# A change to a kernel

A Trainium2 kernel in raw Bass. Each change is traced through the code before it is run; then its result is given, and at the end why.

## The inputs

From the reference program:

~~~python
D_MODEL = 1024
BATCH = 1
SEQ = 512
DEPTH = 1
D_MIX = D_MODEL
N_DN_HEADS = 4
DN_HEAD_DIM = 128
D_DN = N_DN_HEADS * DN_HEAD_DIM
CONV_K = 4
CHUNK = 64
POOL_WINDOWS = (2, 4, 8, 16)
N_POOL_GROUPS = len(POOL_WINDOWS)
D_POOL = D_MIX - D_DN
POOL_GROUP_DIM = D_POOL // N_POOL_GROUPS
D_IN_PROJ = 4 * D_DN + 2 * N_DN_HEADS + D_POOL
SPLITS = (3 * D_DN, 4 * D_DN, 4 * D_DN + N_DN_HEADS, 4 * D_DN + 2 * N_DN_HEADS)
N_EXPERTS = 32
TOP_K = 4
D_EXPERT = D_MODEL
SWIGLU_LIMIT = 7.0
SWIGLU_ALPHA = 1.702
MOE_BLOCK = 256
RMS_EPS = 1e-6
L2_EPS = 1e-6
kernel_name = 'hybrid_deltanet_pool_moe_block'
_drawn_inputs = setup_inputs
def setup_inputs(seed: int = 0) -> dict:
    key = jax.random.key(seed)
    ks = jax.random.split(key, 18)
    L = DEPTH
    f32 = jnp.float32
    def nrm(k, shape, scale):
        return jax.random.normal(k, shape, f32) * scale
    x = nrm(ks[0], (BATCH, SEQ, D_MODEL), 1.0)
    attn_norm_w = 1.0 + nrm(ks[1], (L, D_MODEL), 0.02)
    w_in = nrm(ks[2], (L, D_MODEL, D_IN_PROJ), D_MODEL ** -0.5)
    conv_w = nrm(ks[3], (L, CONV_K, 3 * D_DN), CONV_K ** -0.5)
    a_log = jnp.log(jax.random.uniform(ks[4], (L, N_DN_HEADS), f32, 1.0, 16.0))
    dt = jnp.exp(jax.random.uniform(ks[5], (L, N_DN_HEADS), f32, math.log(1e-3), math.log(1e-1)))
    dt_bias = dt + jnp.log(-jnp.expm1(-dt))
    dn_norm_w = 1.0 + nrm(ks[6], (L, DN_HEAD_DIM), 0.02)
    pool_w = nrm(ks[7], (L, N_POOL_GROUPS, POOL_GROUP_DIM, POOL_GROUP_DIM), POOL_GROUP_DIM ** -0.5)
    pool_scale = 1.0 + nrm(ks[8], (L, D_POOL), 0.1)
    w_out = nrm(ks[9], (L, D_MIX, D_MODEL), D_MIX ** -0.5)
    ffn_norm_w = 1.0 + nrm(ks[10], (L, D_MODEL), 0.02)
    w_router = nrm(ks[11], (L, D_MODEL, N_EXPERTS), D_MODEL ** -0.5)
    b_router = nrm(ks[12], (L, N_EXPERTS), 0.01)
    w_gate_up = nrm(ks[13], (L, N_EXPERTS, D_MODEL, 2 * D_EXPERT), D_MODEL ** -0.5)
    b_gate_up = nrm(ks[14], (L, N_EXPERTS, 2 * D_EXPERT), 0.01)
    w_down = nrm(ks[15], (L, N_EXPERTS, D_EXPERT, D_MODEL), D_EXPERT ** -0.5)
    b_down = nrm(ks[16], (L, N_EXPERTS, D_MODEL), 0.01)
    final_norm_w = 1.0 + nrm(ks[17], (D_MODEL,), 0.02)
    return {'x': x, 'attn_norm_w': attn_norm_w, 'w_in': w_in, 'conv_w': conv_w,
            'a_log': a_log, 'dt_bias': dt_bias, 'dn_norm_w': dn_norm_w,
            'pool_w': pool_w, 'pool_scale': pool_scale, 'w_out': w_out,
            'ffn_norm_w': ffn_norm_w, 'w_router': w_router, 'b_router': b_router,
            'w_gate_up': w_gate_up, 'b_gate_up': b_gate_up, 'w_down': w_down,
            'b_down': b_down, 'final_norm_w': final_norm_w}
def setup_inputs(seed=0):
    import zlib
    import numpy as np
    out = dict(_drawn_inputs(seed))
    spreads = {}
    factors = {'b_gate_up': 8.0, 'b_down': 8.0, 'final_norm_w': 2.871}
    for name, (base, spread) in spreads.items():
        noise = np.random.default_rng([zlib.crc32(name.encode()), seed]).standard_normal(out[name].shape)
        drawn = base * np.exp(spread * noise) if base else spread * noise
        out[name] = __import__('jax').numpy.asarray(drawn.astype(out[name].dtype))
    for name, factor in factors.items():
        out[name] = (out[name] * factor).astype(out[name].dtype)
    return out
~~~

## The kernel

This version passes the check below. Parts that the changes do not touch are left out, as marked.

~~~python
import math
from contextlib import ExitStack
import concourse.bass as bass
from concourse import mybir
F32, I32, U32, BF16 = mybir.dt.float32, mybir.dt.int32, mybir.dt.uint32, mybir.dt.bfloat16
ALU, ACT, AX = mybir.AluOpType, mybir.ActivationFunctionType, mybir.AxisListType
P = 128
D = 1024
T = 512
TB = T // P
KD = D // P
H = 4
CONV = 4
CH = 64
NCH = T // CH
# ... lines 16 to 19 left out
E, TOPK = 32, 4
SLOTS = 32
Q = P // SLOTS
QD = D // Q
MAXB = T * TOPK // SLOTS + E
# ... lines 25 to 27 left out
OOB = 4096.0
UNIT = 2 * D
NGU = KD
NU = KD + KD // 2
RING = 20
AHEAD = 4
EARLY = 2
def moe_block(nc, x, attn_norm_w, w_in, conv_w, a_log, dt_bias, dn_norm_w, pool_w, pool_scale, w_out,
              ffn_norm_w, w_router, b_router, w_gate_up, b_gate_up, w_down, b_down, final_norm_w,
              out, pair_rows, x1_rows):
    ctx = ExitStack()
    with ctx:
        def sb(name, shape, dt=F32):
            return ctx.enter_context(nc.sbuf_tensor(name, shape, dt))
        def sem(name):
            return ctx.enter_context(nc.semaphore(name))
        ring = sb("ring", [P, RING * UNIT])
        late = ring[:, EARLY * UNIT:]
# ... lines 46 to 55 left out
        qkv = room(0, NQKV, T)
        qs, ks, vs = qkv[:, 0:H], qkv[:, H:2 * H], qkv[:, 2 * H:]
        UU = room(2048, NC, P)
        WT = room(4096, NC, 2, CH)
        zs = room(6144, H, T)
        win = room(8192, 3, KD * 256).rearrange("p n (k c) -> p n k c", k=KD)
        h2 = room(8192, TB, D)
        junk = room(14400, D)
        GUM, NG, BI, AT, TM, YM = [room(14336 + 1024 * i, NC, CH) for i in range(6)]
        KKD, TRv = YM, YM
        sqq = room(20480, H, T)
        VTOK = room(20480, NC, P)
        wout = room(14336, KD, D)
        pbuf = room(22528, 4, PAD + T)
        KTOK = room(24640, NC, P)
        cbuf = [room(26688 + 512 * i, T) for i in range(2)]
        ba_part = room(27904, T)
        osq = room(27904, P)
        h2T = room(24576, KD, T)
        braw = ring[:, UNIT:UNIT + 768]
        bias_part = ring[:, UNIT + 768:UNIT + 1920].rearrange("p (n c) -> p n c", n=3)
        QKT = ring[:, UNIT:UNIT + 1024].rearrange("p (c f) -> p c f", c=NC)
        STs = ring[:, UNIT + 1024:UNIT + 1536].rearrange("p (a b d) -> p a b d", a=2, b=2)
        DIAG = ring[:, UNIT + 1536:2 * UNIT].rearrange("p (c f) -> p c f", c=4)
        X0, HOMES = 16, 18
        xs = ring[:, X0 * UNIT:HOMES * UNIT].rearrange("p (b d) -> p b d", b=TB)
        taken = [HOMES * UNIT]
        def early(*dims, dt=F32):
            n = math.prod(dims) // (2 if dt == BF16 else 1)
            v = ring[:, taken[0]:taken[0] + n]
            taken[0] += n
            assert taken[0] <= RING * UNIT
            v = v if dt == F32 else v.bitcast(dt)
            names = "abc"[:len(dims)]
            return v if len(dims) == 1 else v.rearrange(f"p ({' '.join(names)}) -> p {' '.join(names)}",
                                                        **dict(zip(names, dims)))
        hbuf = sb("hbuf", [P, KD * T])
        hT = hbuf[:, :].rearrange("p (k t) -> p k t", k=KD)
        cat = sb("cat", [P, KD * T])
        catT = cat[:, :].rearrange("p (k t) -> p k t", k=KD)
        xdiag = cat[:, 0:TB * P].rearrange("p (b i) -> p b i", b=TB)
        DX = cat[:, 0:1024].rearrange("p (c f) -> p c f", c=NC)
        TRk = DX
        TR = cat[:, 1024:2048].rearrange("p (c f) -> p c f", c=NC)
        lg_part = cat[:, 1536:2048]
        aux = sb("aux", [P, 2304])
# ... lines 102 to 106 left out
        h2p = [v.bitcast(BF16).rearrange("p (b d) -> p b d", b=TB) for v in (
            hbuf[:, 0:TB * D // 2], hbuf[:, TB * D // 2:], aux[:, 0:TB * D // 2])]
        cst = early(8, P)
        ident, ones, same, lowS, causal, later, first, second = [cst[:, i, :] for i in range(8)]
        E3 = sb("E3", [96, SLOTS], BF16)
        iotas = room(27712, 3, CH).bitcast(I32)
        iotaf = sb("iotaf", [P, T + SLOTS])
# ... lines 114 to 116 left out
        pcol = sb("pcol", [P, 61])
        NANW, NCV, NDN, NPS = 0, 8, 56, 57
        sm = sb("sm", [P, 48])
        epsc = sb("epsc", [P, 2])
# ... lines 121 to 130 left out
        bch = sb("bch", [P, 2, 2])
        bcr = sb("bcr", [P, 2 * H + E])
        shared = early(2 * (PAD + T))
        pool_t = shared[:, :].rearrange("p (a b) -> p a b", a=2)
        fnw = shared[:, 0:D]
        bias3 = cat[0:96, 0:3 * D // 2].bitcast(BF16)
# ... lines 137 to 140 left out
        tk = early(4, TB, TOPK)
        oh, ohw = [cat[:, a:a + 512].rearrange("p (b e k) -> p b e k", b=TB, e=E) for a in (2560, 3072)]
        maskf = cat[:, 3712:3840].rearrange("p (b e) -> p b e", b=TB)
        chn = cat[:, 3584:3712].rearrange("p (b e) -> p b e", b=TB)
        nbi = early(E, dt=I32)
# ... lines 146 to 149 left out
        rank = sb("rank", [P, TB, E])
        gi = early(TB, E, 2)
        tab = sb("tab", [1, 3 * E + 1 + 2 * P], I32)
        USED, VISIT = E + 1 + 2 * P, 2 * E + 1 + 2 * P
        key = cat[:, 2336:2400].rearrange("p (n e) -> p n e", n=2)
        kcol = early(4)
        pml = cat[:, 2048:2304].rearrange("p (n c) -> p n c", n=2)
        hot = cat[:, 1536:1792].bitcast(BF16).rearrange("p (b q s) -> p b q s", b=TB, q=Q)
        gip = sb("gip", [P, TB, E, 6], BF16)
        gie = sb("gie", [P, TB, 6], BF16)
        selu = sb("selu", [96, SLOTS], BF16)
        seld = sb("seld", [96, SLOTS], BF16)
        xgT = cat[:, 2304:2560]
        gc, sg, uc, act_, actT = [cat[:, a:a + 256].rearrange("p (n c) -> p n c", n=2)
# ... lines 164 to 170 stand in the diff
        def bank(b, a=None):
            v = ps[:, b, :]
            return v.rearrange("p (a b) -> p a b", a=a) if a else v
        def gu_bank(half):
            return (0, 3)[half]
        def quarter(v, q, half):
            return v.rearrange("p s (j r) -> p s j r", r=P)[:, :, 4 * half:4 * half + 4, SLOTS * q:SLOTS * (q + 1)]
        def bc(v, n, at):
            return v.unsqueeze(at).to_broadcast([*v.shape[:at], n, *v.shape[at:]])
        x_in = [sem(f"x_in{i}") for i in range(TB)]
        par_in, wba_in, bc_in, pool_router_in, fnw_in, wout_in, braw_in = [sem(n) for n in (
            "par_in", "wba_in", "bc_in", "pool_router_in", "fnw_in", "wout_in", "braw_in")]
        win_in = [sem(f"win_in{i}") for i in range(3)]
        slot_in = [sem(f"slot_in{i}") for i in range(RING)]
# ... lines 185 to 192 stand in the diff
            "gin_ok", "gexp_in", "gln_in", "g_ok", "gcum_ps", "gcs_ok", "gex_ok", "spread_ok")]
        prep_ps, ktok_ps, vtok_ps = [sem(n) for n in (
            "prep_ps", "ktok_ps", "vtok_ps")]
        dx_ok, dexp_ok, nk_ok, rt_ok, rr_ok, ktok_ok, tr0_ok, tm_ok = [sem(n) for n in (
            "dx_ok", "dexp_ok", "nk_ok", "rt_ok", "rr_ok", "ktok_ok", "tr0_ok", "tm_ok")]
        qkt_ok, sqq_ok, nq_ok, vtok_ok, y_ps, ym_ok, tr_ps, tr_ok, trkv_ok = [sem(n) for n in (
            "qkt_ok", "sqq_ok", "nq_ok", "vtok_ok", "y_ps", "ym_ok", "tr_ps", "tr_ok", "trkv_ok")]
        u_ps, u_ok, w_ps, w_ok, kdn_ok, ws_ps, vn_ok, su_ps, st_ok, o_ps, o_ok = [sem(n) for n in (
            "u_ps", "u_ok", "w_ps", "w_ok", "kdn_ok", "ws_ps", "vn_ok", "su_ps", "st_ok", "o_ps", "o_ok")]
        intra_ok, osq_ok, oms_ok, ort_ok, diag_ok, dtr_ps, cat_ok = [sem(n) for n in (
# ... lines 203 to 205 left out
        pool_ps, pooled_ok, op_ps, x1_ok, s2_ok, h2_ok, h2t_ps, h2t_lo, lg_ps = [sem(n) for n in (
            "pool_ps", "pooled_ok", "op_ps", "x1_ok", "s2_ok", "h2_ok", "h2t_ps", "h2t_lo", "lg_ps")]
        top_ok, texp_ok, mask_ok, rank_ps, ebc_ok, tab_ps, tab_ok = [sem(n) for n in (
            "top_ok", "texp_ok", "mask_ok", "rank_ps", "ebc_ok", "tab_ps", "tab_ok")]
        info_step, slot_ok, seld_ok, sel_step, hot_ok, gat_ps, idx_ps, gu_half, xgt_ok = [sem(n) for n in (
            "info_step", "slot_ok", "seld_ok", "sel_step", "hot_ok", "gat_ps", "idx_ps", "gu_half", "xgt_ok")]
        gub_used, w_used, gc_ok, uc_step, sg_ok, act_ok, actt_ok, dnb_used, ys_ok, scattered, rowi_ok = [sem(n) for n in (
            "gub_used", "w_used", "gc_ok", "uc_step", "sg_ok", "act_ok", "actt_ok", "dnb_used", "ys_ok",
            "scattered", "rowi_ok")]
        fin_sum, fin_sq, fin_rt, fin_o, stored, act_step = [sem(n) for n in (
# ... lines 216 to 222 stand in the diff
                n[0] += 1
                ins.then_inc(s, 1)
                eng.wait_ge(s, start + n[0])
            link.n = n
            return link
        def unit_src(e, u):
            if u < NGU:
                return w_gate_up[0, bass.ds(e, 1), u * P:(u + 1) * P, :].rearrange("a p c -> (a p) c")
            c = 2 * (u - NGU)
            return w_down[0, bass.ds(e, 1), c * P:(c + 2) * P, :].rearrange("a (c p) n -> p (a c) n", c=2)
        def unit_dst(slot, u):
            v = ring[:, slot * UNIT:(slot + 1) * UNIT]
            return v if u < NGU else v.rearrange("p (c n) -> p c n", c=2)
        def slot_of(j, u):
            return (NU * j + u) % RING, (NU * j + u) // RING
        block = ctx.enter_context(nc.Block())
# ... lines 239 to 245 stand in the diff
            return ps[:, b:b + 2, :].rearrange("p a (c f) -> p (a c) f", f=f)
        def group(a):
            return slice(NC // 2 * a, NC // 2 * (a + 1))
        def colb(v, n):
            return bc(v, n, 2)
        def mask(v, n):
            return bc(v, n, 1)
        @block.sync
        def _(sp):
            for b in range(TB):
                sp.dma_start(xs[:, b, :], x[0, b * P:(b + 1) * P, :]).then_inc(x_in[b], 16)
            w_in_v = w_in[0].rearrange("(k p) c -> p k c", p=P)
            pieces = (H * P, H * P + 256, 0, 256, 2 * H * P, 2 * H * P + 256, C_P, C_P + 256, C_Z, C_Z + 256)
            def load_piece(n):
                sp.dma_start(win[:, n % 3], w_in_v[:, :, bass.ds(pieces[n], 256)]).then_inc(win_in[n % 3], 16)
# ... lines 261 to 272 left out
                sp.dma_start(unit_dst(slot, u), unit_src(e, u)).then_inc(slot_in[slot], 16)
            load_unit(0, 0, 0)
            sp.wait_ge(proj_ps, 2)
            load_piece(3)
            sp.wait_ge(bias_ok, 1)
# ... lines 278 to 286 stand in the diff
            load_unit(0, 8, 8)
            sp.wait_ge(pool_mix, 4)
            sp.dma_start(fnw, ffn_norm_w.to_broadcast([P, D])).then_inc(fnw_in, 16)
            load_unit(1, 1, 13)
            sp.wait_ge(ws_ps, NCH - 1)
# ... lines 292 to 298 left out
            load_unit(0, 5, 5)
            sp.wait_ge(op_ps, 2 * TB)
            sp.wait_ge(bias_out, 6 * 16)
            sp.dma_start(cat[0:96, 0:1024], bias_rows[0].rearrange("(r c) -> r c", r=96)).then_inc(bias_home, 16)
            sp.dma_start(cat[0:96, 1024:1536], bias_rows[1].rearrange("(r c) -> r c", r=96)).then_inc(bias_home, 16)
# ... lines 304 to 309 stand in the diff
                load_unit(n // NU, n % NU, n)
            sp.wait_ge(h2p_ok, 3 * TB)
            for n in (6, 7):
                load_unit(n // NU, n % NU, n)
            sp.wait_ge(stored, 16)
            for n in range(X0, HOMES):
                load_unit(n // NU, n % NU, n)
            sp.wait_ge(tab_ok, 1)
            sp.wait_ge(gi_ok, 1)
            for n in range(HOMES, RING):
                load_unit(n // NU, n % NU, n)
            def refill(e):
                used = sp.value_load(tab[0:1, e + USED:e + USED + 1], min_val=0, max_val=MAXB * NU)
                following = {ne: sp.value_load(tab[0:1, VISIT + e + ne:VISIT + e + ne + 1], min_val=0, max_val=E - 1)
                             for ne in (1, 2) if e + ne < E}
                for u in range(NU):
                    n = NU * e + u + RING
                    if n >= NU * E:
                        continue
                    landed = n - AHEAD
                    sp.wait_ge(w_used, used + (u + 1))
                    sp.wait_ge(slot_in[landed % RING], (landed // RING + 1) * 16)
# ... lines 332 to 348 stand in the diff
            G = nc.gpsimd
            link = chain(pool, pool_step)
            imprecise = dict(allow_small_or_imprecise_dtypes=True)
            G.iota(iotas[:, 0, :], pattern=[[1, CH]], base=0, channel_multiplier=0).then_inc(iota_ok, 1)
            G.iota(iotas[:, 1, :], pattern=[[0, CH]], base=0, channel_multiplier=1).then_inc(iota_ok, 1)
            G.iota(iotaf[:, :], pattern=[[1, T + SLOTS]], base=0, channel_multiplier=0, **imprecise).then_inc(iota_ok, 1)
            G.iota(rowbase[:, :], pattern=[[TOPK * P, TB]], base=-int(OOB), channel_multiplier=TOPK,
                   **imprecise).then_inc(iota_ok, 1)
            G.iota(pidx[:, :], pattern=[[0, 1]], base=0, channel_multiplier=1, **imprecise).then_inc(iota_ok, 1)
            G.memset(epsc[:, 0:1], RMS_EPS).then_inc(const_ok, 1)
            G.memset(epsc[:, 1:2], L2_EPS).then_inc(const_ok, 1)
# ... lines 360 to 367 left out
            G.affine_select(out=ident, in_=ident, compare_op=ALU.not_equal, fill=1.0, base=0,
                            pattern=[[-1, P]], channel_multiplier=1).then_inc(const_ok, 1)
            for dst, src, cmp, up in ((lowS, ones, ALU.is_gt, 1), (causal, same, ALU.is_ge, 1), (later, same, ALU.is_gt, -1)):
                G.affine_select(out=dst, in_=src, compare_op=cmp, fill=0.0, base=0,
                                pattern=[[up, P]], channel_multiplier=-up).then_inc(const_ok, 1)
            for q in range(Q):
                r = slice(SLOTS * q, SLOTS * (q + 1))
                link(G.memset(S4[r, :], 0.0))
                ins = G.affine_select(out=S4[r, :], in_=S4[r, :], compare_op=ALU.not_equal, fill=1.0, base=0,
                                      pattern=[[-1, SLOTS]], channel_multiplier=1)
                if q < Q - 1:
                    link(ins)
                else:
                    ins.then_inc(const_ok, 1)
            for g in range(3):
                link(G.memset(E3[32 * g:32 * g + 32, :], 0.0))
                link(G.affine_select(out=E3[32 * g:32 * g + 32, :], in_=E3[32 * g:32 * g + 32, :],
                                     compare_op=ALU.not_equal, fill=1.0, base=0, pattern=[[-1, SLOTS]],
                                     channel_multiplier=1))
            pool.wait_ge(const_ok, 6)
            link(G.tensor_copy(cstb[:, 0, :], lowS))
            link(G.tensor_copy(cstb[:, 1, :], ones))
            for q in range(Q):
# ... lines 391 to 396 stand in the diff
                ins = G.tensor_copy(pieces[:, n, :], braw)
                if n < 2:
                    link(ins)
                    link(G.tensor_tensor(braw, braw, pieces[:, n, :], ALU.subtract))
                else:
                    ins.then_inc(bias_ok, 1)
            pool.wait_ge(lvl_ok, 1)
            pool.wait_ge(g_ok, 1)
            G.tensor_tensor(GUM, mask(cz, NC), colb(gt[:, 8], CH), ALU.mult).then_inc(spread_ok, 1)
            pool.wait_ge(gcs_ok, 1)
# ... lines 407 to 412 stand in the diff
                while s < w:
                    dst = pool_t[:, i % 2]
                    link(G.tensor_tensor(dst[:, PAD:], src[:, PAD:], src[:, PAD - s:PAD + T - s], ALU.add))
                    src, s, i = dst, 2 * s, i + 1
# ... lines 417 to 435 left out
            over_choices(bc(bc(iotaf[:, 0:TOPK], E, 1), TB, 1), chn)
            link(G.tensor_tensor(gi[:, :, :, 1], maskb[:, :, :], bc(rowbase[:, :], E, 2), ALU.mult))
            link(G.tensor_tensor(gi[:, :, :, 1], gi[:, :, :, 1], chn, ALU.add))
            pool.wait_ge(top_ok, 2)
            over_choices(bc(tk[:, 3], E, 2), gi[:, :, :, 0])
            for n in range(3):
                ins = G.tensor_copy(gip[:, :, :, 2 * n:2 * n + 2], gi[:, :, :, :])
                if n < 2:
                    link(ins)
                    link(G.tensor_tensor(gi[:, :, :, :], gi[:, :, :, :], gip[:, :, :, 2 * n:2 * n + 2], ALU.subtract))
# ... lines 446 to 462 stand in the diff
            link = chain(act, act_step)
            def row(v):
                return v.rearrange("p a t -> p (a t)")
            def param(row, n, src):
                act.dma_start(prow[row:row + n, :], src).then_inc(par_in, 16)
            param(NANW, KD, attn_norm_w.rearrange("l (k p) -> (l k) p", p=P))
# ... lines 469 to 471 left out
            act.wait_ge(const_ok, 2)
            link(A(sm[:, 8:9], epsc[:, 0:1], ACT.Sqrt))
            for b in range(TB):
                act.wait_ge(x_in[b], 16)
                link(A(junk, xs[:, b, :], ACT.Square, accum_out=sm[:, b:b + 1]))
                A(sm[:, 4 + b:5 + b], sm[:, b:b + 1], ACT.Sqrt, scale=1.0 / D, bias=epsc[:, 0:1]).then_inc(std_ok, 1)
            act.wait_ge(pcol_ok, 1)
            for k in range(2, KD):
                act.wait_ge(xt_ps, k + 1)
                A(hT[:, k, :], bank(k if k < KD - 1 else 2), ACT.Copy, scale=pcol[:, NANW + k:NANW + k + 1]).then_inc(hraw_ok, 1)
            def tap(m):
                n = tap_of(m)
                act.wait_ge(proj_ps, m + 1)
                A(cbuf[m % 2], bank(m % 2), ACT.Copy,
                  scale=pcol[:, NCV + n_conv * NQKV + n:NCV + n_conv * NQKV + n + 1]).then_inc(tap_ok, 1)
            def silu(m):
                act.wait_ge(conv_ok, m + 1)
                A(qkv[:, tap_of(m), :], cbuf[m % 2], ACT.Silu).then_inc(silu_ok, 1)
            def keep_pool(g):
                act.wait_ge(proj_ps, NQKV + g + 1)
                A(pbuf[:, g, PAD:], bank((NQKV + g) % 2), ACT.Copy).then_inc(silu_ok, 1)
            def silu_z(h):
                act.wait_ge(proj_ps, NQKV + H + h + 1)
                A(zs[:, h, :], bank((NQKV + H + h) % 2), ACT.Silu).then_inc(silu_ok, 1)
            def keep_k_tokens(a):
                act.wait_ge(ktok_ps, a + 1)
                for i in range(2):
                    c = NC // 2 * a + 4 * i
                    A(KTOK[:, c:c + 4], bank(6 + i, 4), ACT.Copy).then_inc(ktok_ok, 1)
            def keep_v_tokens(a):
                act.wait_ge(vtok_ps, a + 1)
                for i in range(2):
                    c = NC // 2 * a + 4 * i
                    A(VTOK[:, c:c + 4], bank(6 + i, 4), ACT.Copy).then_inc(vtok_ok, 1)
            def keep_inverse(s, a):
                act.wait_ge(tr_ps, 2 * s + a + 1)
                A(TR[:, group(a)], bank(3 + 2 * a, 8), ACT.Copy, scale=-1.0).then_inc(tr_ok, 1)
            def keep_u(a):
                act.wait_ge(u_ps, a + 1)
                for i in range(2):
                    c = NC // 2 * a + 4 * i
                    A(UU[:, c:c + 4], bank((2, 6)[a] + i, 4), ACT.Copy).then_inc(u_ok, 1)
            def keep_w(a):
                act.wait_ge(w_ps, a + 1)
                for hh in range(2):
                    A(WT[:, group(a), hh, :], bank(4 + hh, 8), ACT.Copy).then_inc(w_ok, 1)
            def squares_o(n):
                act.wait_ge(o_ok, n + 1)
                for c in (2 * n, 2 * n + 1):
                    ins = A(osq, UU[:, c, :], ACT.Square, accum_out=so[:, 0, c:c + 1])
                    if c == 2 * n:
                        link(ins)
                    else:
                        ins.then_inc(osq_ok, 1)
                        act.wait_ge(osq_ok, n + 1)
            def keep_intra(n):
                act.wait_ge(o_ps, n + 1)
                A(UU[:, 2 * n:2 * n + 2], bank(7, 4)[:, 2:4], ACT.Copy).then_inc(intra_ok, 1)
            def root_o(b):
                act.wait_ge(oms_ok, b + 1)
                A(so[:, 2, 4 * b:4 * b + 4], so[:, 1, 4 * b:4 * b + 4], ACT.Sqrt).then_inc(ort_ok, 1)
            def keep_pooled(g):
                act.wait_ge(pool_ps, g + 1)
                A(catT[:, H + g, :], bank(5), ACT.Copy, scale=pcol[:, NPS + g:NPS + g + 1]).then_inc(pooled_ok, 1)
# ... lines 536 to 538 left out
            A(gt[:, 2], gt[:, 1], ACT.Exp).then_inc(gexp_in, 1)
            A(gt[:, 3], gt[:, 10], ACT.Exp, scale=-1.0).then_inc(gexp_in, 1)
            A(gt[:, 4, 0:2], bch[:, 1], ACT.Exp).then_inc(gexp_in, 1)
# ... lines 542 to 544 left out
            A(gt[:, 6], gt[:, 5], ACT.Ln).then_inc(gexp_in, 1)
# ... lines 546 to 550 left out
            A(gex[:, :, :], gcs[:, :, :], ACT.Exp).then_inc(gex_ok, 1)
            tap(4)
            silu(4)
            for a in range(2):
                act.wait_ge(dx_ok, a + 1)
                A(DX[:, group(a)], DX[:, group(a)], ACT.Exp).then_inc(dexp_ok, 1)
            tap(5)
            act.wait_ge(nk_ok, 1)
            A(nk[:, 1], nk[:, 0], ACT.Sqrt, bias=epsc[:, 1:2]).then_inc(rt_ok, 1)
# ... lines 560 to 567 left out
            for h in range(H):
                A(sqq[:, h], qs[:, h], ACT.Square).then_inc(sqq_ok, 1)
# ... lines 570 to 622 left out
            for b in range(TB):
# ... lines 624 to 626 left out
                link(A(ps[:, 2:4, :].rearrange("p a b -> p (a b)"), xs[:, b, :], ACT.Square, accum_out=sm[:, 20 + b:21 + b]))
                A(sm[:, 24 + b:25 + b], sm[:, 20 + b:21 + b], ACT.Sqrt, scale=1.0 / D, bias=epsc[:, 0:1]).then_inc(s2_ok, 1)
            for b in range(TB):
                act.wait_ge(h2_ok, b + 1)
                A(h2p[0][:, b, :], h2[:, b, :], ACT.Copy).then_inc(h2p_ok, 1)
                act.wait_ge(h2t_ps, 2 * b + 2)
                A(h2T[:, 4:8, b * P:(b + 1) * P], bank(5 + 2 * (b % 2), 4), ACT.Copy).then_inc(h2t_hi, 1)
            for b in range(TB):
                act.wait_ge(less_ok, b + 1)
                A(h2p[1][:, b, :], h2[:, b, :], ACT.Copy).then_inc(h2p_ok, 1)
            act.wait_ge(top_ok, 1)
            A(tk[:, 1], tk[:, 2], ACT.Exp).then_inc(texp_ok, 1)
            for b in range(TB):
                act.wait_ge(less_ok, TB + b + 1)
                A(h2p[2][:, b, :], h2[:, b, :], ACT.Copy).then_inc(h2p_ok, 1)
            act.wait_ge(tab_ok, 1)
            blocks = act.value_load(tab[0:1, E:E + 1], min_val=E, max_val=MAXB)
            def activate(g):
                for half in range(2):
                    act.wait_ge(gc_ok, 2 * g + (half + 1))
                    A(sg[:, half], gc[:, half], ACT.Sigmoid, scale=ALPHA).then_inc(sg_ok, 1)
                act.wait_ge(w_used, g * NU + NU)
                act.wait_ge(slot_ok, g + 1)
                act.wait_ge(scattered, g * 16)
# ... lines 651 to 660 stand in the diff
        def _(dve):
            V = nc.vector
            link = chain(dve, dve_step)
            def step(ins, s, count):
                ins.then_inc(s, 1)
                dve.wait_ge(s, count)
# ... lines 667 to 685 left out
            def rstd_diagonal(b):
                dve.wait_ge(const_ok, 3)
                dve.wait_ge(std_ok, b + 1)
                link(V.reciprocal(sm[:, 8 + b:9 + b], sm[:, 4 + b:5 + b]))
                V.tensor_scalar(xdiag[:, b, :], ident, sm[:, 8 + b:9 + b], None, ALU.mult).then_inc(xdiag_ok, 1)
            rstd_diagonal(0)
            rstd_diagonal(1)
            dve.wait_ge(pcol_ps, 1)
            step(V.tensor_copy(pcol[:, :], ps[:, 7, 0:61]), pcol_ok, 1)
# ... lines 695 to 701 stand in the diff
                if k >= 2:
                    dve.wait_ge(hraw_ok, k - 1)
                V.tensor_tensor(hT[:, k, :], hT[:, k, :], bank(7), ALU.mult).then_inc(ht_ok, 1)
            def turned(a):
                V.transpose(TM[:, group(a)].rearrange("p c f -> p (c f)"),
# ... lines 707 to 710 left out
            def conv(m):
                t, n = cbuf[m % 2], tap_of(m)
                dve.wait_ge(tap_ok, m + 1)
                for j in range(1, CONV):
                    at = NCV + (n_conv - j) * NQKV + n
                    ins = V.scalar_tensor_tensor(out=t[:, j:], in0=bank(m % 2)[:, 0:T - j], scalar=pcol[:, at:at + 1],
                                                 in1=t[:, j:], op0=ALU.mult, op1=ALU.add)
                    if j < n_conv:
                        link(ins)
                    else:
                        ins.then_inc(conv_ok, 1)
# ... lines 722 to 727 left out
            dve.wait_ge(part_ps, 1)
            V.tensor_copy(ba_part, bank(6)).then_inc(part_ok, 1)
# ... lines 730 to 733 left out
            step(V.reciprocal(icnt[:, :], icnt[:, :]), lvl_ok, 1)
# ... lines 735 to 739 left out
            link(V.tensor_tensor(chunked(gt[:, 0]), ba[:, :, 1, :], bc(bch[:, 0], NCH, 1), ALU.add))
            link(V.tensor_scalar(gt[:, 1], gt[:, 0], -1.0, None, ALU.mult))
            step(V.tensor_tensor(gt[:, 1], gt[:, 1], gt[:, 0], ALU.min), gin_ok, 1)
            conv(1)
            dve.wait_ge(gexp_in, 3)
            step(V.tensor_scalar(gt[:, 5], gt[:, 2], 1.0, None, ALU.add), gln_in, 1)
# ... lines 746 to 756 left out
            step(V.scalar_tensor_tensor(out=chunked(gt[:, 8]), in0=chunked(gt[:, 7]), scalar=-1.0,
                                        in1=bc(gt[:, 4, 0:2], NCH, 1), op0=ALU.mult, op1=ALU.mult), g_ok, 1)
# ... lines 759 to 761 left out
            for hh in range(2):
                r = slice(CH * hh, CH * (hh + 1))
                ins = V.tensor_tensor(gcs[r, 1], gcs[r, 1], gcs[r, 0], ALU.subtract)
                if hh == 0:
                    link(ins)
                else:
                    step(ins, gcs_ok, 1)
# ... lines 769 to 776 left out
            step(V.tensor_reduce(nk[:, 0], KKD, AX.X, ALU.add), nk_ok, 1)
# ... lines 778 to 780 left out
            step(V.tensor_tensor(kcs[:, 0], nk[:, 2], gt[:, 9], ALU.mult), rr_ok, 1)
# ... lines 782 to 830 left out
            step(V.tensor_scalar(nq[:, :], nq[:, :], L2_EPS, P * RMS_EPS, ALU.add, ALU.mult), nq_ok, 1)
# ... lines 832 to 849 left out
            def state(n):
                dve.wait_ge(su_ps, n)
                su = ps[:, 2:4, 0:2 * P].rearrange("p a (b d) -> p a b d", b=2)
                if n == 1:
                    step(V.tensor_copy(state_view(n), su), st_ok, n)
                else:
                    step(V.tensor_tensor(state_view(n), STs, su, ALU.add), st_ok, n)
# ... lines 857 to 860 left out
            def output(n):
                dve.wait_ge(intra_ok, n)
                for a in range(2):
                    c = 2 * n + a
                    ins = V.scalar_tensor_tensor(out=UU[:, c, :], in0=bank(7, 4)[:, a], scalar=gex[:, 0, c:c + 1],
                                                 in1=UU[:, c, :], op0=ALU.mult, op1=ALU.add)
                ins.then_inc(o_ok, 1)
# ... lines 868 to 877 left out
            def merged(b):
                dve.wait_ge(dtr_ps, b + 1)
                dve.wait_ge(silu_ok, NQKV + 2 * H)
                V.scalar_tensor_tensor(out=catT[:, 0:H, b * P:(b + 1) * P], in0=bank(4 + b % 2, H), scalar=pcol[:, NDN:NDN + 1],
# ... lines 882 to 919 left out
            for b in range(TB):
                for half in range(2):
                    n = 2 * b + half
                    dve.wait_ge(op_ps, n + 1)
                    v = xs[:, b, 512 * half:512 * (half + 1)]
# ... lines 925 to 927 left out
                link(V.reciprocal(sm[:, 40 + b:41 + b], sm[:, 24 + b:25 + b]))
                V.scalar_tensor_tensor(out=h2[:, b, :], in0=xs[:, b, :], scalar=sm[:, 40 + b:41 + b], in1=fnw,
# ... lines 930 to 933 left out
            dve.wait_ge(part_ps, 2)
            V.tensor_copy(lg_part, bank(4)).then_inc(part_ok, 1)
            dve.wait_ge(lg_ps, 1)
            link(V.tensor_tensor(lgs[:, :, :], ps[:, 0, 0:TB * E].rearrange("p (b e) -> p b e", b=TB),
                                 bc(bcr[:, 2 * H:], TB, 1), ALU.add))
# ... lines 939 to 941 left out
            link(V.tensor_copy(tk[:, 0], i8[:, :, 0:TOPK]))
            step(V.tensor_tensor(tk[:, 2], v8[:, :, 0:TOPK], bc(v8[:, :, 0], TOPK, 2), ALU.subtract), top_ok, 1)
            link(V.tensor_tensor(oh[:, :, :, :], bc(bc(iotaf[:, 0:E], TB, 1), TOPK, 3), bc(tk[:, 0], E, 2), ALU.is_equal))
            link(V.tensor_reduce(maskf, oh[:, :, :, :], AX.X, ALU.add))
            step(V.tensor_copy(maskb[:, :, :], maskf), mask_ok, 1)
# ... lines 947 to 949 left out
            step(V.tensor_tensor(tk[:, 3], tk[:, 1], bc(nbf[:, 0, 8:8 + TB], TOPK, 2), ALU.mult), top_ok, 2)
# ... lines 951 to 955 left out
            link(V.tensor_scalar(nbf[:, 0, :], ps[:, 1, TB * E:(TB + 1) * E], float(SLOTS - 1), None, ALU.add))
            link(V.tensor_copy(nbi[:, :], nbf[:, 0, :]))
            link(V.tensor_scalar(nbi[:, :], nbi[:, :], SLOTS.bit_length() - 1, None, ALU.arith_shift_right))
            link(V.tensor_copy(nbf[:, 0, :], nbi[:, :]))
            link(V.tensor_scalar(nbf[:, 0, :], nbf[:, 0, :], 1.0, None, ALU.max))
            link(V.scalar_tensor_tensor(out=key[:, 0, :], in0=nbf[:, 0, :], scalar=float(E), in1=iotaf[:, 0:E],
# ... lines 962 to 969 left out
            link(V.tensor_scalar(kcol[:, 2:3], kcol[:, 0:1], -2.0, float(2 * E + 1), ALU.mult, ALU.add))
# ... lines 971 to 976 left out
            step(V.tensor_copy(pml[:, 1, :], pidx[:, 0:1].to_broadcast([P, P])), ebc_ok, 1)
# ... lines 978 to 988 left out
            link(V.tensor_scalar(ebc[:, 2:3], ebc[:, 0:1], float(E), float(T), ALU.is_ge, ALU.mult))
            link(V.scalar_tensor_tensor(out=ebc[:, 3:4], in0=ebc[:, 3:4], scalar=float(SLOTS), in1=ebc[:, 2:3],
                                        op0=ALU.mult, op1=ALU.add))
            link(V.tensor_scalar(ebc[:, 1:2], ebc[:, 3:4], float(T), None, ALU.min))
            link(V.tensor_scalar(ebc[:, 0:1], ebc[:, 0:1], float(E - 1), None, ALU.min))
            link(V.tensor_scalar(key[:, 1, :], iotaf[:, 0:E], ebc[:, 0:1], None, ALU.is_equal))
            link(V.tensor_tensor(key[:, 1, :], key[:, 1, :], key[:, 0, :], ALU.mult))
            step(V.tensor_reduce(ebc[:, 0:1], key[:, 1, :], AX.X, ALU.add), ebc_ok, 2)
            link(V.tensor_copy(tab[0:1, VISIT:VISIT + E], key[0:1, 0, :]))
            link(V.memset(tab[0:1, 0:1], 0))
            link(V.tensor_copy(tab[0:1, 1:E + 1], nbf[0:1, 2, :]))
            dve.wait_ge(tab_ps, 2)
            link(V.tensor_copy(tab[0:1, E + 1:USED], ps[0:1, 2, 0:2 * P]))
            step(V.tensor_scalar(tab[0:1, USED:VISIT], nbf[0:1, 2, :], float(NU), float(-NU), ALU.mult, ALU.add), tab_ok, 1)
            def make_hot(g, count):
                e = dve.value_load(tab[0:1, bass.ds(g + (E + 1), 1)], min_val=0, max_val=E - 1)
                s0 = dve.value_load(tab[0:1, bass.ds(g + (E + 1 + P), 1)], min_val=0, max_val=T)
                V.tensor_copy(selu[:, :], E3[:, bass.ds(e, 1)].to_broadcast([96, SLOTS])).then_inc(sel_step, 1)
                V.tensor_copy(gie[:, :, :], gip[:, :, bass.ds(e, 1), :].rearrange("p b a c -> p b (a c)")).then_inc(sel_step, 1)
                slots = bc(bc(iotaf[:, bass.ds(s0, SLOTS)], Q, 1), TB, 1)
                mine = bc(bc(rank[:, :, bass.ds(e, 1)].rearrange("p b a -> p (b a)"), Q, 2), SLOTS, 3)
                dve.wait_ge(sel_step, count * 2)
                step(V.tensor_tensor(hot[:, :, :, :], slots, mine, ALU.is_equal), hot_ok, count)
# ... lines 1012 to 1015 left out
                V.transpose(xgT, ps[:, 2, 0:QD]).then_inc(xgt_ok, 1)
            rows_T(1)
            blocks = dve.value_load(tab[0:1, E:E + 1], min_val=E, max_val=MAXB)
            def swiglu(g):
# ... lines 1020 to 1028 stand in the diff
                make_hot(g + 1, g + 2)
                for half in range(2):
                    n = 2 * g + half
                    if half == 0:
                        dve.wait_ge(gu_half, g + 1)
                    else:
                        dve.wait_ge(w_used, g * NU + NGU)
                    b = gu_bank(half)
                    V.tensor_scalar(gc[:, half], ps[:, b, 0:P], LIMIT, None, ALU.min).then_inc(gc_ok, 1)
                    step(V.tensor_scalar(uc[:, half], ps[:, b, P:2 * P], -LIMIT, LIMIT, ALU.max, ALU.min),
                         uc_step, n * 2 + 1)
                    dve.wait_ge(gc_ok, n + 1)
                    step(V.scalar_tensor_tensor(out=uc[:, half], in0=uc[:, half], scalar=1.0, in1=gc[:, half], op0=ALU.add,
                                                op1=ALU.mult), uc_step, n * 2 + 2)
                    dve.wait_ge(sg_ok, n + 1)
                    step(V.tensor_tensor(act_[:, half], uc[:, half], sg[:, half], ALU.mult), act_ok, n + 1)
                    V.transpose(actT[:, half], act_[:, half]).then_inc(actt_ok, 1)
# ... lines 1046 to 1066 stand in the diff
            mm, tr = nc.tensor.matmul, nc.tensor.transpose
            def x_transposed(b, k, to):
                return tr(bank(to)[:, b * P:(b + 1) * P], xs[:, b, k * P:(k + 1) * P], ident)
            pe.wait_ge(const_ok, 3)
            for b in range(TB):
                pe.wait_ge(x_in[b], 16)
                for k in range(KD - 1):
                    last = x_transposed(b, k, k)
                    if b == TB - 1:
                        last.then_inc(xt_ps, 1)
                if b == 1:
                    pe.wait_ge(par_in, 16 * 4)
                    tr(ps[:, 7, 0:61], prow[:, :], ident[0:61, 0:61]).then_inc(pcol_ps, 1)
            pe.wait_ge(const_ok, 6)
            pe.wait_ge(pcol_ok, 1)
            for b in range(TB):
                pe.wait_ge(xdiag_ok, b + 1)
                last = mm(bank(7)[:, b * P:(b + 1) * P], ones, xdiag[:, b, :], start=True, stop=True)
            last.then_inc(rrow_ps, 1)
            pe.wait_ge(hraw_ok, 1)
            for b in range(TB):
                last = x_transposed(b, KD - 1, 2)
            last.then_inc(xt_ps, 1)
            def project(m, lo=0, hi=KD):
# ... lines 1091 to 1098 left out
                for k in range(lo, hi):
                    if m == 0:
                        pe.wait_ge(ht_ok, k + 1)
                    last = mm(bank(m % 2), win[:, piece % 3, k, m % 2 * P:(m % 2 + 1) * P], hT[:, k, :], start=k == 0,
# ... lines 1103 to 1123 left out
            def four_chunks(out, w, src, s):
                for k in range(KD):
                    q = k % Q
                    last = mm(out[SLOTS * q:SLOTS * (q + 1), :], w[:, k, :], src[:, k, :], start=k < Q, stop=k >= Q)
# ... lines 1128 to 1258 left out
            four_chunks(bank(6), wba, hT, part_ps)
            project(1)
            pe.wait_ge(const_ok, 7)
            pe.wait_ge(part_ok, 1)
# ... lines 1263 to 1385 left out
            four_chunks(bank(4), wrt, h2T, part_ps)
            pe.wait_ge(part_ok, 2)
# ... lines 1388 to 1402 left out
            def gather(count, free):
# ... lines 1404 to 1406 left out
                for b in range(TB):
                    for n in range(3):
                        for q in range(Q):
# ... lines 1410 to 1413 left out
            def numbers(free):
                if free is not None:
                    pe.wait_ge(slot_ok, free)
# ... lines 1417 to 1424 left out
            pe.wait_ge(bias_home, 2 * 16)
            def expert_block(g, e):
                def landed(u):
                    slot, turn = slot_of(e, u)
                    pe.wait_ge(slot_in[slot], (turn + 1) * 16)
                    return ring[:, slot * UNIT:(slot + 1) * UNIT].rearrange("p (s c) -> p s c", s=2)
                bias = bias3[:, 0:2 * D].rearrange("p (s c) -> p s c", s=2)
                pe.wait_ge(xgt_ok, g + 1)
                pe.wait_ge(actt_ok, 2 * g)
                for half in range(2):
                    for q in range(Q):
# ... lines 1436 to 1438 left out
                for half in range(2):
                    for u in range(NGU):
                        w = landed(u)
                        for q in range(Q):
# ... lines 1443 to 1445 left out
                        if half:
                            last.then_inc(w_used, 1)
# ... lines 1448 to 1453 left out
                for q in range(Q):
                    last = mm(ps[SLOTS * q:SLOTS * (q + 1), 1, 0:QD], seld[:, :],
                              bias3[:, 2 * D + q * QD:2 * D + (q + 1) * QD], start=True, stop=False)
                last.then_inc(dnb_used, 1)
                for u in range(NGU, NU):
                    w = landed(u)
                    pe.wait_ge(actt_ok, 2 * g + (1 if u < NGU + 2 else 2))
                    for i in range(2):
                        c = 2 * (u - NGU) + i
                        for q in range(Q):
# ... lines 1464 to 1466 left out
                    last.then_inc(w_used, 1)
            for e in range(E):
                lo = pe.value_load(tab[0:1, e:e + 1], min_val=0, max_val=MAXB)
                hi = pe.value_load(tab[0:1, e + 1:e + 2], min_val=0, max_val=MAXB)
                with pe.Fori(lo, hi) as g:
# ... lines 1472 to 1474 left out
def kernel(**inputs):
# ... lines 1476 to 1484 left out
    args.append(nc.dram_tensor("out_dram", (1, T, D), F32, kind="ExternalOutput").ap())
# ... lines 1486 to 1490 left out
~~~

## The check

Each version is built for the chip and then run in the instruction-level simulator with its race detector on. The run must end, and the outputs must be finite and agree with the reference within bounds. A version can fail by a data race, a semaphore race, a deadlock, NaN or inf, wrong values, a read of memory that it has not written, or a refusal by the build. The simulator fills memory that was never written with NaN and refuses most reads of bytes that still belong to an earlier tile.

## Change 1, to the kernel above

~~~diff
--- before.py
+++ after.py
@@ -164,7 +164,7 @@
                                   for a in (2560, 2816, 3072, 3328, 3584)]
         ys = cat[:, 3840:4096]
         wslot = sb("wslot", [P, 2])
-        rowj = sb("rowj", [P, 1], I32)
+        rowj = sb("rowj", [P, 2], I32)
         rowi = sb("rowi", [P, 1], I32)
         qcol = sb("qcol", [P, 1], I32)
         ps = ctx.enter_context(nc.psum_tensor("ps", [P, 8, 512], F32))
@@ -185,8 +185,8 @@
         y_in = [sem(f"y_in{i}") for i in range(TB)]
         iota_ok, const_ok, lvl_ok, pool_step, pool_mix, bias_ok = [sem(n) for n in (
             "iota_ok", "const_ok", "lvl_ok", "pool_step", "pool_mix", "bias_ok")]
-        std_ok, xdiag_ok, pcol_ps, pcol_ok, xt_ps, ht_ok, hraw_ok, hraw2_ok, rrow_ps = [sem(n) for n in (
-            "std_ok", "xdiag_ok", "pcol_ps", "pcol_ok", "xt_ps", "ht_ok", "hraw_ok", "hraw2_ok", "rrow_ps")]
+        std_ok, xdiag_ok, pcol_ps, pcol_ok, xt_ps, ht_ok, hraw_ok, rrow_ps = [sem(n) for n in (
+            "std_ok", "xdiag_ok", "pcol_ps", "pcol_ok", "xt_ps", "ht_ok", "hraw_ok", "rrow_ps")]
         proj_ps, tap_ok, conv_ok, silu_ok, ba_ps, dve_step = [sem(n) for n in (
             "proj_ps", "tap_ok", "conv_ok", "silu_ok", "ba_ps", "dve_step")]
         gin_ok, gexp_in, gln_in, g_ok, gcum_ps, gcs_ok, gex_ok, spread_ok = [sem(n) for n in (
@@ -216,7 +216,7 @@
             "fin_sum", "fin_sq", "fin_rt", "fin_o", "stored", "act_step")]
         h2t_hi, bias_out, bias_home, gi_ok, less_ok, h2p_ok = [sem(n) for n in (
             "h2t_hi", "bias_out", "bias_home", "gi_ok", "less_ok", "h2p_ok")]
-        part_ps, part_ok = [sem(n) for n in ("part_ps", "part_ok")]
+        part_ps, part_ok, zeroed = [sem(n) for n in ("part_ps", "part_ok", "zeroed")]
         def chain(eng, s, start=0):
             n = [0]
             def link(ins):
@@ -239,7 +239,11 @@
         y_pairs = pair_rows.rearrange("(t k q) c -> t (k q c)", k=TOPK, q=Q)
         n_conv = CONV - 1
         LEVELS = 5
-        bias_rows = (pair_rows[0:384, :].rearrange("r c -> (r c)"), pair_rows[384:576, :].rearrange("r c -> (r c)"))
+        bias_rows = (x1_rows[0:96, :].rearrange("r c -> (r c)"), x1_rows[96:144, :].rearrange("r c -> (r c)"))
+        x1_quarters = x1_rows.rearrange("t (q c) -> (t q) c", q=Q)
+        zeros = cat[:, 2048:2048 + D]
+        pairs_in = ring[:, 4 * UNIT:12 * UNIT].rearrange("p (b c) -> p b c", b=TB)
+        assert all(not 4 <= slot_of(E - 1, u)[0] < 12 for u in range(NU))
         def tap_of(m):
             return m + H if m < H else (m - H if m < 2 * H else m)
         def pair_bank(b, f):
@@ -278,9 +282,13 @@
             for i in range(3):
                 sp.dma_start(bias_rows[0].rearrange("(n p c) -> n p c", n=3, p=P)[i], bias_part[:, i, 0:256]).then_inc(bias_out, 16)
                 sp.dma_start(bias_rows[1].rearrange("(n p c) -> n p c", n=3, p=P)[i], bias_part[:, i, 256:]).then_inc(bias_out, 16)
+            sp.wait_ge(const_ok, 8)
             for n in range(4, 10):
                 sp.wait_ge(proj_ps, 2 * (n - 2))
                 load_piece(n)
+                if n < 4 + TB:
+                    sp.dma_start(y_pairs[(n - 4) * P:(n - 3) * P, :].rearrange("t (k c) -> t k c", k=TOPK),
+                                 bc(zeros, TOPK, 1)).then_inc(zeroed, 16)
             sp.wait_ge(u_ps, 2)
             sp.dma_start(wout[:, :, :], w_out[0].rearrange("(k p) c -> p k c", p=P)).then_inc(wout_in, 16)
             sp.wait_ge(proj_ps, 18)
@@ -304,6 +312,7 @@
             for n in (9, 10, 11, 12):
                 load_unit(n // NU, n % NU, n)
             sp.wait_ge(h2_ok, TB)
+            sp.wait_ge(bias_home, 2 * 16)
             sp.dma_start(x1_rows.rearrange("(b p) d -> p b d", p=P), xs).then_inc(stored, 16)
             sp.wait_ge(part_ps, 2)
             for n in (14, 15):
@@ -332,17 +341,19 @@
                     load_unit(following[n // NU - e], n % NU, n % RING)
             for e in range(E - 1):
                 refill(e)
+            others = sp.value_load(tab[0:1, E - 1:E], min_val=E - 1, max_val=MAXB)
+            sp.wait_ge(scattered, others * 16)
+            for b in range(TB):
+                sp.dma_start(pairs_in[:, b], y_pairs[b * P:(b + 1) * P, :]).then_inc(y_in[b], 16)
             blocks = sp.value_load(tab[0:1, E:E + 1], min_val=E, max_val=MAXB)
             sp.wait_ge(w_used, blocks * NU)
             sp.dma_start(fnw, final_norm_w.rearrange("(a n) -> a n", a=1).to_broadcast([P, D])).then_inc(fnw_in, 16)
-            for b in range(TB):
-                sp.dma_start(xs[:, b, :], x1_rows[b * P:(b + 1) * P, :]).then_inc(y_in[b], 16)
             sp.wait_ge(scattered, blocks * 16)
             for b in range(TB):
-                sp.dma_start(ring[:, b * TOPK * D:(b + 1) * TOPK * D], y_pairs[b * P:(b + 1) * P, :]).then_inc(y_in[b], 16)
+                sp.dma_start(xs[:, b, :], x1_rows[b * P:(b + 1) * P, :]).then_inc(x_in[b], 16)
             for b in range(TB):
                 sp.wait_ge(fin_o, b + 1)
-                sp.dma_start(out[0, b * P:(b + 1) * P, :], ring[:, b * TOPK * D:b * TOPK * D + D]).then_inc(stored, 16)
+                sp.dma_start(out[0, b * P:(b + 1) * P, :], xs[:, b, :]).then_inc(stored, 16)
             sp.wait_ge(stored, 16 * (TB + 1))
         @block.gpsimd
         def _(pool):
@@ -391,6 +402,7 @@
                 link(G.memset(qcol[SLOTS * q:SLOTS * (q + 1), :], q))
             link(G.memset(pool_t[:, :, 0:PAD], 0.0))
             link(G.memset(pbuf[:, :, 0:PAD], 0.0))
+            G.memset(zeros, 0.0).then_inc(const_ok, 1)
             pool.wait_ge(braw_in, 2 * 16)
             pieces = bias_part.bitcast(BF16)
             for n in range(3):
@@ -407,6 +419,7 @@
             G.tensor_tensor(NG, mask(negC, NC), colb(gcs[:, 0], CH), ALU.subtract).then_inc(spread_ok, 1)
             pool.wait_ge(rr_ok, 1)
             G.tensor_tensor(BI, mask(identC, NC), colb(kcs[:, 0], CH), ALU.mult).then_inc(spread_ok, 1)
+            pool.wait_ge(zeroed, TB * 16)
             for g, w in enumerate(WINDOWS):
                 pool.wait_ge(silu_ok, NQKV + g + 1)
                 src, s, i = pbuf[:, g], 1, 0
@@ -446,17 +459,23 @@
                 else:
                     ins.then_inc(gi_ok, 1)
             pool.wait_ge(tab_ok, 1)
+            pool.wait_ge(stored, 16)
+            others = pool.value_load(tab[0:1, E - 1:E], min_val=E - 1, max_val=MAXB)
             blocks = pool.value_load(tab[0:1, E:E + 1], min_val=E, max_val=MAXB)
-            with pool.Fori(0, blocks) as g:
+            def scatter_block(g, into, n, op):
                 pool.wait_ge(slot_ok, g + 1)
                 pool.wait_ge(scattered, g * 16)
-                G.tensor_tensor(rowi[:, :], rowj[:, :], qcol[:, :], ALU.add).then_inc(rowi_ok, 1)
+                G.tensor_tensor(rowi[:, :], rowj[:, n:n + 1], qcol[:, :], ALU.add).then_inc(rowi_ok, 1)
                 pool.wait_ge(rowi_ok, g + 1)
                 pool.wait_ge(ys_ok, g + 1)
-                limit = pool.snap(g + T * TOPK * Q)
+                limit = pool.snap(g + T * Q * (1 if n else TOPK))
                 G.indirect_dma_start(
-                    out=pair_rows, out_offset=bass.IndirectOffsetOnAxis(ap=rowi[:, 0:1], axis=0),
-                    in_=ys, in_offset=None, bounds_check=limit, oob_is_err=False).then_inc(scattered, 16)
+                    out=into, out_offset=bass.IndirectOffsetOnAxis(ap=rowi[:, 0:1], axis=0),
+                    in_=ys, in_offset=None, bounds_check=limit, oob_is_err=False, **op).then_inc(scattered, 16)
+            with pool.Fori(0, others) as g:
+                scatter_block(g, pair_rows, 0, {})
+            with pool.Fori(others, blocks) as g:
+                scatter_block(g, x1_quarters, 1, dict(compute_op=ALU.add))
         @block.scalar
         def _(act):
             A = nc.scalar.activation
@@ -651,10 +670,10 @@
                 A(ys, ps[:, 1, 0:QD], ACT.Copy, scale=wslot[:, 0:1]).then_inc(ys_ok, 1)
             with act.Fori(0, blocks) as g:
                 activate(g)
+            link(A(sm[:, 36:37], epsc[:, 0:1], ACT.Sqrt))
             for b in range(TB):
                 act.wait_ge(fin_sum, b + 1)
-                base = b * TOPK * D + D
-                A(ring[:, base:base + D], xs[:, b, :], ACT.Square, accum_out=sm[:, 28 + b:29 + b]).then_inc(fin_sq, 1)
+                A(pairs_in[:, b, D:2 * D], xs[:, b, :], ACT.Square, accum_out=sm[:, 28 + b:29 + b]).then_inc(fin_sq, 1)
                 act.wait_ge(fin_sq, b + 1)
                 A(sm[:, 32 + b:33 + b], sm[:, 28 + b:29 + b], ACT.Sqrt, scale=1.0 / D, bias=epsc[:, 0:1]).then_inc(fin_rt, 1)
         @block.vector
@@ -695,7 +714,7 @@
             rstd_diagonal(2)
             for k in range(2):
                 dve.wait_ge(xt_ps, k + 1)
-                step(V.tensor_scalar(hT[:, k, :], bank(k), pcol[:, NANW + k:NANW + k + 1], None, ALU.mult), hraw2_ok, k + 1)
+                link(V.tensor_scalar(hT[:, k, :], bank(k), pcol[:, NANW + k:NANW + k + 1], None, ALU.mult))
             rstd_diagonal(3)
             dve.wait_ge(rrow_ps, 1)
             for k in range(KD):
@@ -1020,9 +1039,11 @@
                 dve.wait_ge(idx_ps, g + 1)
                 dve.wait_ge(ys_ok, g)
                 step(V.tensor_reduce(wslot[:, :], ps[:, 7, 0:6].rearrange("p (n c) -> p c n", n=3), AX.X, ALU.add),
-                     info_step, g + 1)
+                     info_step, g * 2 + 1)
                 dve.wait_ge(rowi_ok, g)
-                V.tensor_scalar(rowj[:, :], wslot[:, 1:2], OOB, float(Q), ALU.add, ALU.mult).then_inc(slot_ok, 1)
+                step(V.tensor_scalar(rowj[:, 0:1], wslot[:, 1:2], OOB, float(Q), ALU.add, ALU.mult), info_step, g * 2 + 2)
+                V.tensor_scalar(rowj[:, 1:2], rowj[:, 0:1], 4, 2, ALU.arith_shift_right,
+                                ALU.logical_shift_left).then_inc(slot_ok, 1)
                 dve.wait_ge(dnb_used, g)
                 step(V.tensor_copy(seld[:, :], selu[:, :]), seld_ok, g + 1)
                 dve.wait_ge(gub_used, g + 1)
@@ -1046,21 +1067,18 @@
                 rows_T(g + 2)
             with dve.Fori(0, blocks) as g:
                 swiglu(g)
+            for b in range(TB):
+                dve.wait_ge(y_in[b], 16)
+                for k in range(1, TOPK):
+                    link(V.tensor_tensor(pairs_in[:, b, 0:D], pairs_in[:, b, 0:D], pairs_in[:, b, k * D:(k + 1) * D], ALU.add))
+            for b in range(TB):
+                dve.wait_ge(x_in[b], 32)
+                step(V.tensor_tensor(xs[:, b, :], xs[:, b, :], pairs_in[:, b, 0:D], ALU.add), fin_sum, b + 1)
             dve.wait_ge(fnw_in, 32)
-            for b in range(TB):
-                dve.wait_ge(y_in[b], 32)
-                for k in range(TOPK):
-                    y = ring[:, (b * TOPK + k) * D:(b * TOPK + k + 1) * D]
-                    ins = V.tensor_tensor(xs[:, b, :], xs[:, b, :], y, ALU.add)
-                    if k < TOPK - 1:
-                        link(ins)
-                    else:
-                        step(ins, fin_sum, b + 1)
             for b in range(TB):
                 dve.wait_ge(fin_rt, b + 1)
                 link(V.reciprocal(sm[:, 44 + b:45 + b], sm[:, 32 + b:33 + b]))
-                V.scalar_tensor_tensor(out=ring[:, b * TOPK * D:b * TOPK * D + D], in0=xs[:, b, :],
-                                       scalar=sm[:, 44 + b:45 + b], in1=fnw, op0=ALU.mult,
+                V.scalar_tensor_tensor(out=xs[:, b, :], in0=xs[:, b, :], scalar=sm[:, 44 + b:45 + b], in1=fnw, op0=ALU.mult,
                                        op1=ALU.mult).then_inc(fin_o, 1)
         @block.tensor
         def _(pe):
~~~

### Trace

1. Hunks in order.
 - `rowj` becomes [P, 2].
 - `hraw2_ok` is dropped and `zeroed` added, so the semaphore count is unchanged.
 - `bias_rows` moves to `x1_rows`. `x1_quarters`, `zeros` (cat 2048:3072) and `pairs_in` (ring slots 4..11) are new.
 - SP writes zeros to `y_pairs` beside pieces 4..7.
 - The x1 store gains a wait on `bias_home`.
 - SP loads the pairs early, reloads x1 on `x_in`, and stores from `xs`.
 - Pool gains the `zeros` memset, a wait on `zeroed`, a wait on `stored`, and two scatter loops, the second with add.
 - ACT gains a Sqrt into sm[:, 36:37], and its Square output moves to `pairs_in`.
 - DVE links the two hT writes, writes `rowj` column 1, and has a new final sum.

2. Bias scratch. `x1_rows[0:96]` holds 96*1024 = 98304 elements = 3*128*256, and also 96*1024 on the way home. `x1_rows[96:144]` holds 49152 = 3*128*128 = 96*512. Could the x1 store overwrite bytes that are still being read? SP now has `sp.wait_ge(bias_home, 2 * 16)` immediately before the store, and the home DMAs follow `bias_out` 96. Both are full counts, so the reuse is ordered.

3. `const_ok`. Printed increments are two epsc memsets, ident (3), three selects (6) and the last S4 select (7). The waits at 2, 3, 6 and 7 agree with that. The new memset gives 8. Can it satisfy PE's wait for 7 before S4 finishes? The E3, cstb, qcol, pool_t and pbuf links stand between them, all on Pool, the E3 ones each waiting for completion. The Trainium skill's GPSIMD page warns that cores drift between consecutive instructions, but an increment is posted only when all eight cores are done, and cores take their instructions in order. So the S4 increment precedes. SP's wait for 8 needs only Pool work that comes before its wait for `braw_in`, so no cycle arises.

4. Zero fill. SP's loop n = 4, 5, 6, 7 writes tokens 0:128, 128:256, 256:384, 384:512. The destination is [128, 4, 1024] and the source `bc(zeros, TOPK, 1)` is [128, 4, 1024] with a repeated source, which may repeat. Total increments are 64, and Pool waits for TB*16 = 64.
 Who overwrites cat 2048:3072? `keep_pooled` writes catT[:, 4] and catT[:, 5] there, after `pool_ps`, whose inputs come from Pool's mixing loop, placed after the `zeroed` wait. `DX`, `TR` and `xdiag` end by 2048. `merged` writes catT 0:4 only. Aliases in left-out lines cannot be checked.

5. Does that wait deadlock? The last fill needs `proj_ps` 10, for n = 7. Pool's next work needs `silu_ok` NQKV+1, which belongs to projection 13 or later. Spreads needed earlier are issued above the wait. Nothing printed that leads to projection 10 needs the pool windows.

6. Row numbers. A real slot has `wslot[:,1] + OOB` = 4t + k, so column 0 is 16t + 4k. For t = 5, k = 3 that is 92; 92 >> 4 = 5; 5 << 2 = 20; adding q gives 20..23, the quarters of x1 row 5. For t = 511 the maximum is 2047. An empty slot gives 16384, then 4096, above the limit 2048 + g with g < 96. Column 0 still gives 16384 against 8192 + g. Both shifts are raw-bit operations on int32 in SBUF, legal on VectorE, and column 1 reads column 0 only after `info_step` g*2+2. At g = 0 the waits are 1, 2; at g = 40, 81, 82. Each trip adds two increments.

7. `rowj` hazards. The DVE write follows `rowi_ok` g, and Pool reads after `slot_ok` g+1, posted by the column 1 write, which itself follows column 0. That closes both columns.

8. Split point. `tab[1:E+1]` holds the inclusive counts, so tab[31] is the number of blocks of the first 31 visits and tab[32] the total. Pool's loops run g from 0 to others-1, then others to blocks-1, keeping global g for `slot_ok`, `scattered` and `ys_ok`. The pairs of the last visit are never written to `pair_rows`; they stay zero from step 4 and are added into x1 instead. Each pair is thus counted once.

9. Accumulating scatter. The DMA page warns about repeated indices and accumulates in flight. One expert receives a token at most once, so indices inside one block are unique. Between blocks, `pool.wait_ge(scattered, g * 16)` waits for full counts. The x1 store is finished through `pool.wait_ge(stored, 16)`; the other `stored` increments come only after `fin_o`. Add is issued from GpSimd, where accumulation is supported, with fp32 on both sides.

10. Early pair loads. Visit 31 uses n = 372..383, slots 12..19 and 0..3. Visit 30 uses 360..371, slots 0..11. refill(30) issues only n = 380..383, slots 0..3. So slots 4..11 are free after visit 30. SP waits for `scattered` at others*16; each scatter follows `ys_ok`, and ACT waits for `w_used` at g*NU+NU before `ys`. PE's reads of visit 30 are therefore complete. Can a later scatter fill that count early? Scatters are serialized, so no. The reads of `y_pairs` follow both zero fills and overwriting scatters through Pool. All refills are issued before the wait, so PE can always proceed.

11. Reload of x1. `xs` lies in slots 16 and 17, used by visit 31. SP waits for `w_used` blocks*NU and `scattered` blocks*16 first. `x_in[b]` had 16 from the input load and reaches 32; DVE waits for 32.

12. Tail. `pairs_in` is [P, 4, 4096]: 8*2048 = 16384 columns. DVE links k = 1, 2, 3 per b, then adds into `xs` and posts `fin_sum`. ACT's Square overwrites the k = 1 quarter, already read through the links. Its Sqrt leads to `fin_rt`, so DVE's in-place scaling of `xs` follows ACT's read. SP stores after `fin_o`. The moved `fnw_in` 32 wait still precedes the use of `fnw`.

13. Removed `hraw2_ok`: both writes now wait on `dve_step` with static counts, before any multiplication of hT. The printed dynamic loops contain no `link`, so the later counts remain valid. Column sm 36 has no printed user at that time.

14. The riskiest access is the add into x1 in HBM, closed by `stored` 16 before it, `scattered` g*16 between blocks and `scattered` blocks*16 before the reload. The overlapping pair load is closed by the slot arithmetic. Remaining doubt is hidden cat aliases and the builder's handling of the add form. The forecast is a pass.

Verdict before the run: it passes the check (chance of passing: 83 in 100).

### Result

The version passed the check. It also gave the right result on a Trainium2 chip.

## Why change 1 passed

A near version failed with a semaphore race:

~~~text
SemaphoreRace: SP (I-4273) increments semaphore 134:y_in0 from 16 to 32 and is not ordered after DVE (I-5698)'s wait for it >= 16, which can be met by SP (I-4253) (incremented it to 16) and also by this update: on hardware the wait may pass after either.
~~~

From that version to this one:

~~~diff
--- before.py
+++ after.py
@@ -343,5 +343,4 @@
                 refill(e)
             others = sp.value_load(tab[0:1, E - 1:E], min_val=E - 1, max_val=MAXB)
-            sp.wait_ge(w_used, others * NU)
             sp.wait_ge(scattered, others * 16)
             for b in range(TB):
@@ -352,5 +351,5 @@
             sp.wait_ge(scattered, blocks * 16)
             for b in range(TB):
-                sp.dma_start(xs[:, b, :], x1_rows[b * P:(b + 1) * P, :]).then_inc(y_in[b], 16)
+                sp.dma_start(xs[:, b, :], x1_rows[b * P:(b + 1) * P, :]).then_inc(x_in[b], 16)
             for b in range(TB):
                 sp.wait_ge(fin_o, b + 1)
@@ -1074,5 +1073,5 @@
                     link(V.tensor_tensor(pairs_in[:, b, 0:D], pairs_in[:, b, 0:D], pairs_in[:, b, k * D:(k + 1) * D], ALU.add))
             for b in range(TB):
-                dve.wait_ge(y_in[b], 32)
+                dve.wait_ge(x_in[b], 32)
                 step(V.tensor_tensor(xs[:, b, :], xs[:, b, :], pairs_in[:, b, 0:D], ALU.add), fin_sum, b + 1)
             dve.wait_ge(fnw_in, 32)
~~~

The easiest place to break is the second use of one semaphore per row block. The pair load brings `y_in[b]` to 16, and DVE waits there with `dve.wait_ge(y_in[b], 16)`. In the near version the x1 reload raised the same semaphore to 32. SP issues that reload after `sp.wait_ge(w_used, blocks * NU)` and `sp.wait_ge(scattered, blocks * 16)`, and neither needs DVE to have passed its tail wait or the pair load to have landed. The message names this: SP (I-4273) raises `y_in0` from 16 to 32 with no order after DVE (I-5698)'s wait for 16.

Now `y_in[b]` gets one increment only, and the reload uses `x_in[b]`. Its printed waits for 16 are early ones, on ACT before the first squares and on PE before the transposes. PE posts `w_used` and ACT posts `ys_ok`, which Pool needs before each scatter, later in their own programs. SP waits for both results, so the second increment follows those waits. DVE waits only for 32. The rule comes from the message: an increment that can also meet an earlier threshold must be ordered after that wait or after the increments that the wait counted. The data itself is kept by the same two SP waits, since `xs` lies in ring slots 16 and 17.

The trace in hindsight. The forecast was right. Step 11 holds the deciding place but only half closes it: it counts `x_in[b]` from 16 to 32 and never asks whether the second increment is ordered after the old waits for 16, on ACT and PE, or after the increments they counted. It is ordered after the waits, through `ys_ok` with `scattered` and through `w_used`. Step 10's argument that `scattered` implies `w_used` is supported by the difference: the passing version drops `sp.wait_ge(w_used, others * NU)`. Steps 4 and 14 left hidden `cat` aliases open and step 14 the add form of the scatter; the simulator pass and the right result on the chip settle both for these inputs. Step 8 rested on left-out lines for the inclusive counts, though PE's `lo` and `hi` loads agree.

To carry over. When a later DMA increments a semaphore that already served an earlier load, list every engine's wait at the lower count and find the chain that puts each, or the increments it counted, before the new increment; ordering of the data buffer need not supply it.
